# A change to a kernel

A Trainium2 kernel in raw Bass. Each change is traced through the code before it is run; then its result is given, and at the end why.

## The inputs

From the reference program:

~~~python
D_MODEL = 1024
BATCH = 1
SEQ = 256
DEPTH = 1
MEM_LEN = 256
MEM_HEADS = 4
MEM_HEAD_DIM = D_MODEL // MEM_HEADS
A_HEADS = 8
A_HEAD_DIM = 64
A_WIDTH = A_HEADS * A_HEAD_DIM
MOBA_BLOCK = 256
MOBA_TOPK = 3
B_HEADS = 4
B_QK_DIM = 64
B_V_DIM = 2 * B_QK_DIM
B_QK_WIDTH = B_HEADS * 2 * B_QK_DIM
B_WIDTH = B_HEADS * B_V_DIM
MIX_WIDTH = A_WIDTH + B_WIDTH
IN_WIDTH = 3 * A_WIDTH + 2 * B_QK_WIDTH + B_WIDTH
IN_SPLITS = [A_WIDTH, 2 * A_WIDTH, 3 * A_WIDTH, 3 * A_WIDTH + B_QK_WIDTH, 3 * A_WIDTH + 2 * B_QK_WIDTH]
N_ATT_HEADS = A_HEADS + B_HEADS
REL_BUCKETS = 32
REL_MAX_DIST = 128
D_FF = -(-8 * D_MODEL // (3 * 256)) * 256
Q_BLOCK = 128
EPS = 1e-6
NEG_INF = -1e30
DEPTH_2 = 2
N_A = DEPTH_2 // 2
N_B = DEPTH_2 - N_A
N_MEM = 256
HEAD_DIM = 64
RWKV_HEADS = 12
RWKV_DIM = RWKV_HEADS * HEAD_DIM
MEM_DIM = MEM_HEADS * HEAD_DIM
MIX_WIDTH_2 = RWKV_DIM + MEM_DIM
DECAY_LORA = 64
AAA_LORA = 64
MV_LORA = 32
GATE_LORA = 128
A_IN = RWKV_IN + MEM_DIM
MLA_HEADS = 12
def setup_inputs(seed=0):
    out = dict(first_inputs(seed))
    for name, value in second_inputs(seed + 1).items():
        if name != "x":
            out[name + "_2"] = value
    return out
def setup_inputs(seed=0):
    import zlib
    import numpy as np
    out = dict(_drawn_inputs(seed))
    spreads = {}
    factors = {'moba_out_g': 3.377,
     'diff_subln_g': 3.821,
     'cross_norm_g': 8.0,
     'mem_norm_g': 8.0,
     'ffn_norm_g': 3.448,
     'mem_norm_g_2': 8.0,
     'a_norm1_g_2': 2.951,
     'a_aaa_bias_2': 3.092,
     'a_lnx_g_2': 6.161,
     'a_lnx_b_2': 4.619,
     'a_norm2_g_2': 3.496,
     'kv_norm_g_2': 8.0,
     'kv_latent_g_2': 8.0,
     'b_norm1_g_2': 8.0,
     'b_q_norm_g_2': 8.0,
     'b_norm2_g_2': 4.796,
     'final_norm_g_2': 2.857}
    for name, (base, spread) in spreads.items():
        noise = np.random.default_rng([zlib.crc32(name.encode()), seed]).standard_normal(out[name].shape)
        drawn = base * np.exp(spread * noise) if base else spread * noise
        out[name] = __import__('jax').numpy.asarray(drawn.astype(out[name].dtype))
    for name, factor in factors.items():
        out[name] = (out[name] * factor).astype(out[name].dtype)
    return out
~~~

## The kernel

This version passes the check below. Parts that the changes do not touch are left out, as marked.

~~~python
import math
import numpy as np
import concourse.bass as bass
from concourse import mybir
F32 = mybir.dt.float32
F32R = mybir.dt.float32r
I32 = mybir.dt.int32
ACT = mybir.ActivationFunctionType
ALU = mybir.AluOpType
AX = mybir.AxisListType
P = 128
S = 256
NT = S // P
D = 1024
KT = D // P
# ... lines 16 to 19 left out
HUGE = 3e38
EPS = 1e-6
LNX_EPS = 64e-5
RING = 4
UNIT = 2048
AHEAD = 3
A_HEADS, B_HEADS, MEM_HEADS, RW_HEADS, MLA_HEADS = 8, 4, 4, 12, 12
# ... lines 27 to 36 left out
class Signal:
    def __init__(self, nc, name, step=1, **stages):
        self.sem, self.step = nc.alloc_semaphore(name), step
        self.first, self.count, at = {}, stages, 0
        for stage, n in stages.items():
            self.first[stage] = at
            at += n
    def at(self, stage, n):
        assert 0 <= n < self.count[stage], (stage, n)
        return self.sem, self.step * (self.first[stage] + n + 1)
    def all(self, stage):
        return self.at(stage, self.count[stage] - 1)
# ... lines 49 to 51 left out
    def at(self, chain, n):
        return self.chains[chain].at("all", n)
    def all(self, chain):
        return self.chains[chain].all("all")
    def of(self, chain):
        return self.chains[chain].sem
class Steps:
    def __init__(self, nc, engine, name):
        self.engine, self.sem, self.n = engine, nc.alloc_semaphore(name), 0
    def mark(self, instruction):
        instruction.then_inc(self.sem, 1)
        self.n += 1
        return self.n
    def so_far(self):
        return self.sem, self.n
# ... lines 67 to 128 left out
GAINS = {n: (i, name, w) for i, (n, name, w) in enumerate((
    ("lambda", "diff_lambda", 256), ("moba", "moba_out_g", 512), ("sub", "diff_subln_g", P), ("lat", "kv_latent_g_2", 256),
    ("q", "b_q_norm_g_2", 512)))}
CHANNEL_GAINS = {n: (KT * i, name) for i, (n, name) in enumerate((
    ("mix", "mix_norm_g"), ("cross", "cross_norm_g"), ("ffn0", "ffn_norm_g"), ("final", "final_norm_g"), ("n1", "a_norm1_g_2"),
    ("ffn1", "a_norm2_g_2"), ("kv", "kv_norm_g_2"), ("b1", "b_norm1_g_2"), ("ffn2", "b_norm2_g_2"),
    ("last", "final_norm_g_2"), ("mem", "mem_norm_g"), ("mem2", "mem_norm_g_2")))}
ATTENTIONS = {"a": (8, 1, True), "b": (4, 2, True), "c": (4, 1, False), "m0": (4, 1, False), "m1": (4, 1, False),
              "l": (12, 1, True)}
def by_tile(channels):
    return channels.rearrange("p k (u t) -> p k u t", t=P)
def backwards(channels):
    return by_tile(channels)[:, :, :, ::-1]
LATENT_TURNS = [("k", 0, 2), ("k", 1, 7), ("k", 2, 2), ("k", 3, 4), ("k", 4, 2), ("k", 5, 5), ("q", 0, 4), ("q", 1, 2), ("q", 2, 5),
# ... lines 143 to 149 stand in the diff
    def __init__(self, nc, t, out_dram, total_units):
        self.nc, self.t, self.out_dram = nc, t, out_dram
        self.units, self.of = schedule()
        self.total_units = total_units
        self.signals()
        self.memory()
    def signals(self):
# ... lines 157 to 159 left out
        iters = {n: a[0] for n, a in att.items()}
        turns = {n: len(g) for n, g in TURNS.items()}
# ... lines 162 to 186 left out
        self.rstd_done = Signal(nc, "inverse_rms", **norms)
# ... lines 188 to 206 left out
        self.ch_hi = Signal(nc, "channels_hi", **turns)
        self.ch_lo = Signal(nc, "channels_lo", **turns)
# ... lines 209 to 219 left out
        self.mem_normed = Signal(nc, "memory_rows_normed", mem=2)
# ... lines 221 to 231 left out
        self.ht_a = Signal(nc, "heads_by_act", mk0=1, mk1=1, m1=1, l=6)
        self.qk = Signal(nc, "logits_made", **heads)
        self.maxed = Signal(nc, "logits_maxed", **heads)
        self.exped = Signal(nc, "exps", **heads)
        self.inverse = Signal(nc, "inverse_sums", **iters)
# ... lines 237 to 244 stand in the diff
        self.rw_signals()
    def rw_signals(self):
        nc = self.nc
        self.bias_made = nc.alloc_semaphore("bias_lines_made")
        self.line_kept = nc.alloc_semaphore("bias_lines_kept")
        self.pe_once = Signal(nc, "pe_products", mixcols=1, cols=1, up=12, squares=1, gate=3, norms=3, rk=3)
        self.pool_once = Signal(nc, "pool_made", ident=1, half=1, ones=2, blocks=1, less=2, sig0=1, reset=1, causal=1, k_rot=2)
# ... lines 252 to 254 left out
        self.dve_once = Signal(nc, "dve_made", neg=1, mixcols=1, table=1, lam=3, masks=6, cols=3, scans=6, nrm=2,
# ... lines 256 to 289 left out
    def work(self, name, kb, shape, dtype=F32):
        size = 4 * int(np.prod(shape[1:]))
        assert kb * KB + size <= self.arena_size, (name, kb * KB + size, self.arena_size)
        return self.nc.alloc_sbuf_tensor_at(name, shape, dtype, offset=int(self.arena + kb * KB))
    def memory(self):
# ... lines 295 to 301 left out
        at = nc.sbuf_base + (-nc.sbuf_base) % 64
# ... lines 303 to 313 left out
        self.ident, self.minus_half = self.sb("ident", [P, P]), self.sb("minus_half", [P, 16])
        self.cols = self.sb("cols", [P, 64])
        self.row_rstd = self.sb("row_inverse_rms", [P, 8, 2])
        self.rstd2 = self.sb("rstd2", [P, 16])
        self.stats, self.lamb = self.sb("stats", [P, 4, 8]), self.sb("lambda_", [P, 8])
# ... lines 319 to 321 left out
        self.lnx_eps, self.unit = self.sb("lnx_eps", [P, 1]), self.sb("unit", [P, C])
# ... lines 323 to 329 left out
        work = self.work
        self.ptbuf = work("weights_t", 83, [P, 2 * 512])[:, :]
        self.lbuf = work("logits", 87, [P, 2, 384])
        self.ebuf = work("exps", 90, [P, 3 * 512])[:, :]
        self.diag_at = work("inverse_rms_diagonals", 92, [P, 4, P])
        self.bank = [nc.alloc_psum_tensor(f"bank{b}", [P, 512], F32)[:, :] for b in range(8)]
# ... lines 336 to 339 left out
        self.line, self.bias = work("bias_lines", 32, [NH, RL]), work("bias", 64, [P, NH, 384])
        self.proj = work("proj", 40, [P, NT, 2 * 512])
        self.mem1 = work("mem_rows", 16, [P, NT, D])
        self.wide_masks = work("wide_masks", 0, [P, 13, P])
        self.vector_rows = work("vector_rows", 7, [P, P])
        self.lprod = work("lambda_product", 7.5, [P, 2, 64])
        self.qT = [work("qT_a", 8, [P, 4, S]), work("qT_b", 48, [P, 4, S])]
        self.kT = [work("kT_a", 12, [P, 4, S]), work("kT_b", 52, [P, 4, S])]
        self.gain_rows = work("gain_rows", 6.5, [P, P])
# ... lines 349 to 355 stand in the diff
        self.mem1_squares = work("mem1_squares", 24, [P, NT, D])
        self.cross_v, self.mem_squares = work("cross_v", 16, [P, NT, D]), work("mem_squares", 0, [P, NT, D])
        self.mem2, self.mem2_squares = work("mem2_rows", 56, [P, NT, D]), work("mem2_squares", 44, [P, NT, D])
        self.cross_kT = work("cross_kT", 8, [P, KT, S])
        self.cqT = work("cross_qT", 48, [P, KT, S])
        self.mem_kT = [work(f"mem_kT_{n}", 4 * n, [P, 2, S]) for n in range(2)]
# ... lines 362 to 371 left out
        self.kk, self.lr = work("removal_key", 68, [P, RWB, S]), work("learning_rate", 74, [P, RWB, S])
# ... lines 373 to 383 left out
        self.kb = [work("key_rows_0", 54, [P, RW]), work("key_rows_1", 57, [P, RW]), in_channels("key_rows_2", 12.25, [P, RW])]
# ... lines 385 to 435 left out
    def rstd_cols(self, stage):
        if stage in ROW_NORMS:
            return self.row_rstd[:, ROW_NORMS.index(stage), :]
        return self.ch_rstd[:, CH_NORMS.index(stage), 0:2]
# ... lines 440 to 446 left out
    def attention(self, tag):
        n, step, bias = ATTENTIONS[tag]
        spans = (P, S) if bias else (S, S)
        dv = {"b": P, "c": 256}.get(tag, 64)
        return n, step, spans, (0, spans[0]), sum(spans), dv
    def in_turn(self, tag, i):
        n, step, _ = ATTENTIONS[tag]
# ... lines 454 to 456 left out
    def logit_operands(self, tag, h, tok, k):
        span = self.attention(tag)[2][tok]
        t0 = tok * P
        if tag == "c":
            return self.cqT[:, 2 * h + k, t0:t0 + P], self.cross_kT[:, 2 * h + k, 0:span]
        if tag == "l":
            return self.q96[:, h, t0:t0 + P], self.k96[:, h, 0:span]
        q, kt = {"m0": (self.qmT, self.mem_kT[0]), "m1": (self.qmT1, self.mem_kT[1]), "a": (self.qT[0], self.kT[0]),
                 "b": (self.qT[1], self.kT[1])}[tag]
        p0 = 64 * (h % 2)
        return q[p0:p0 + 64, h // 2, t0:t0 + P], kt[p0:p0 + 64, h // 2, 0:span]
# ... lines 468 to 478 left out
        at, w = {"a": (0, 64), "b": (512, P), "c": (0, 256), "l": (0, 64)}.get(tag, (RW, 64))
# ... lines 480 to 482 left out
    def exps(self, tag, j):
        n, step, _, _, total, _ = self.attention(tag)
        size, slot = 384 if total == 384 else 512, j % (4 if step == 2 or tag == "l" else 2)
        return self.ebuf[:, slot * size:slot * size + total]
# ... lines 487 to 499 left out
    def scale_of(self, tag):
        return {"c": 0.0625, "l": float(QK) ** -0.5}.get(tag, 0.125)
# ... lines 502 to 539 left out
def tensor_program(k):
    nc, PE, bank, ident = k.nc, k.nc.tensor, k.bank, k.ident[:, :]
    def matmul(out, lhs, rhs, start, stop):
        return nc.tensor.matmul(out, lhs, rhs, start=start, stop=stop)
# ... lines 544 to 546 left out
    def turns(stage, groups, *after):
        for sem, value in after:
            PE.wait_ge(sem, value)
        for n in groups:
            tok, k0, m = TURNS[stage][n]
            b = bank[k.turn_bank(stage, n)]
            for j in range(m):
                t = nc.tensor.transpose(b[:, j * P:(j + 1) * P], k.turn_source(stage, tok, k0 + j), ident)
            t.then_inc(k.turned.sem, 1)
# ... lines 556 to 558 left out
        if (stage, n, low) not in known:
# ... lines 560 to 562 left out
        if (stage, part, kk, low) not in known:
# ... lines 564 to 572 left out
        for tok in range(NT):
# ... lines 574 to 587 left out
        low, w = PASSES[p_]
# ... lines 589 to 615 left out
    def channel_block(out, u, cols, k0, n, pitch, x, start, stop, turned=None, split=None):
        s = u % RING
        for p_, (low, w) in enumerate(PASSES):
# ... lines 619 to 627 left out
    def channel_product(name, i, x, turned=None, split=None, between=None):
        u, k0, n = k.of[name][i]
        _, _, _, _, _, width, pitch = k.units[u]
        first, final, tiles = i == 0, i == len(k.of[name]) - 1, width // P
        PE.wait_ge(k.lo_done, u + 1)
        for m_ in range(tiles):
            m = channel_block(k.product_block(name, m_), u, m_ * P, k0, n, pitch, x, first and m_ % 2 == 0,
                              final and m_ % 2 == 1, turned, split)
            if final and m_ == 1 and tiles == 4:
                m.then_inc(k.blocks.sem, 1)
            if m_ == tiles - 1:
                m.then_inc(k.used, 1)
            if between is not None:
                between(m_)
    def channel_job(name, x, turned=None, split=None):
        for i in range(len(k.of[name])):
            channel_product(name, i, x, turned, split)
# ... lines 645 to 665 left out
    def heads_turned(stage, blocks, banks=(4, 5, 6, 7), freed=()):
        for n in range(0, len(blocks), 4):
# ... lines 668 to 670 left out
            for j, (src, rows) in enumerate(blocks[n:n + 4]):
                m = nc.tensor.transpose(b[0:rows, j * P:(j + 1) * P], src, ident)
            m.then_inc(k.ht_turned.sem, 1)
    def column_blocks(src, c0, n):
        return [(src[:, tok, c0 + b * P:c0 + (b + 1) * P], P) for b in range(n) for tok in range(NT)]
    def attention(tag, between=None, after=0):
# ... lines 677 to 691 stand in the diff
                        PE.wait_ge(*(k.maxed if bias else k.exped).at(tag, h - 2))
                for tok in range(NT):
                    for h in (h0, h0 + 1):
                        lhs, rhs = k.logit_operands(tag, h, tok, 0)
                        m = matmul(bank[4 + h % 2][:, off[tok]:off[tok] + spans[tok]], lhs, rhs, True, True)
                        if tok == NT - 1:
                            m.then_inc(k.qk.sem, 1)
            if 1 <= i <= n:
                e = k.exps(tag, (i - 1) * step)
                b = bank[6 + (i - 1) % 2]
                PE.wait_ge(*(k.inverse.at(tag, i - 1) if step == 2 else k.exped.at(tag, i - 1)))
                if i >= 3:
                    PE.wait_ge(*k.pt.at(tag, i - 3))
                for c in range(0, total, P):
                    m = nc.tensor.transpose(b[:, c:c + P], e[:, c:c + P], ident)
                m.then_inc(k.e_turned.sem, 1)
            if 2 <= i < n + 2:
                j_ = i - 2
                b, pt = bank[k.values_bank(tag, j_)], k.ptbuf[:, (j_ % 2) * 512:(j_ % 2) * 512 + total]
                PE.wait_ge(*k.pt.at(tag, j_))
# ... lines 712 to 719 left out
                m.then_inc(k.pv.sem, 1)
# ... lines 721 to 736 left out
    X, M, L, Q = (k.XH, k.XL), (k.MH, k.ML), (k.LH, k.LL), (k.QH, k.QL)
    PE.wait_ge(*k.pool_once.at("ident", 0))
    warm(18, 4)
    PE.wait_ge(k.io_mix, 16)
    nc.tensor.transpose(bank[3][:, 0:KT], k.gain_rows[0:KT, :], k.ident[0:KT, 0:KT]).then_inc(k.pe_once.sem, 1)
# ... lines 742 to 751 left out
    PE.wait_ge(*k.x_gained.all("mix"))
    PE.wait_ge(*k.x_kept.all("mix"))
# ... lines 754 to 756 left out
    unit = one_unit(beside, {n: X if n[0] == "i" else M for n in beside}, "in0", {"ck0": "mem"})
    unit()
    kept("in1")
    def beside_a(i):
        if i == 4:
# ... lines 762 to 766 left out
            nc.tensor.transpose(bank[3][:, P:P + n], k.gain_rows[0:n, :], k.ident[0:n, 0:n]).then_inc(k.pe_once.sem, 1)
        if i < 7:
            unit()
        if i == 4:
            PE.wait_ge(*k.dve_once.at("cols", 1))
# ... lines 772 to 776 left out
    PE.wait_ge(*k.pt.all("a"))
    PE.wait_ge(*k.o.all("a"))
    PE.wait_ge(*k.x_gained.all("mem"))
    def beside_b(i):
        unit()
        if i in (0, 3):
            unit()
    attention("b", beside_b)
    PE.wait_ge(*k.maxed.all("b"))
    PE.wait_ge(*k.pt.all("b"))
    kept("cv1")
    turns("mixed", (0, 1), k.normed.all("moba"))
    turns("mixed", (2, 3), k.normed.all("sub"))
    channel_job("out0", k.OC["mixed"], "mixed")
    turns("mem2", (0, 1, 2, 3), (k.io_mem[1], 16))
    PE.wait_ge(*k.o.all("b"))
    channel_job("out1", k.OC["mixed"])
    PE.wait_ge(*k.x_gained.all("mem2"))
    PE.wait_ge(*k.added.at("cross", 1))
    channel_product("cq0", 0, X, split=("cross", 0))
    channel_product("cq0", 1, X, split=("cross", 0))
    PE.wait_ge(*k.added.at("cross", 3))
    channel_product("cq1", 0, X)
    mean_squares("cross")
    channel_product("cq1", 1, X)
    unit = one_unit(["kv_m0", "kv_m1"], {"kv_m0": M, "kv_m1": M}, "cq0", {"kv_m0": "mem2"})
# ... lines 803 to 820 stand in the diff
    def feed_forward(n):
        name, stage = f"ff{n}", f"ffn{n}"
        def gates_and_values(pair, i):
            u, k0, nk = k.of[name][2 * pair + i]
            par = pair % 2
            PE.wait_ge(k.lo_done, u + 1)
            for j in range(2):
                for c in range(2):
                    m = channel_block(bank[2 * par + j][:, c * S:(c + 1) * S], u, 256 * j + P * c, k0, nk, 512, X,
# ... lines 830 to 922 left out
        for sem, value in freed:
            PE.wait_ge(sem, value)
        rows = k.kcat if which == "k" else k.qr
        for j, (h, tok) in enumerate((h, tok) for h in (2 * pair, 2 * pair + 1) for tok in range(NT)):
# ... lines 927 to 953 left out
    def way_out(kk, blocks, first=False, final=False):
        i, at = divmod(kk, 4)
# ... lines 956 to 980 left out
        _, _, spans, off, total, _ = k.attention("l")
# ... lines 982 to 1032 left out
        for tok in range(NT):
# ... lines 1034 to 1047 left out
    nc, PE, bank, ident = k.nc, k.nc.tensor, k.bank, k.ident[:, :]
# ... lines 1049 to 1160 left out
        elif piece in ("values", "rhs"):
# ... lines 1162 to 1255 left out
def vector_program(k):
    nc, V, bank = k.nc, k.nc.vector, k.bank
# ... lines 1258 to 1265 left out
    def low_part(u, n):
        s, cols = u % RING, slice(n * UNIT // 4, (n + 1) * UNIT // 4)
        assert split["n"] == u
        V.wait_ge(k.hi_done, u + 1)
        low = V.tensor_tensor(k.w_lo[:, s, cols], k.w_raw[:, s, cols], k.w_hi[:, s, cols].bitcast(F32), ALU.subtract)
# ... lines 1271 to 1275 left out
        for tok in range(NT):
# ... lines 1277 to 1280 left out
    def channels_lo(stage, turns):
        hi, low = k.turn_target(stage)
        for n in turns:
            tok, k0, m = TURNS[stage][n]
            cols = (slice(None), slice(k0, k0 + m), slice(tok * P, (tok + 1) * P))
            V.wait_ge(*k.ch_hi.at(stage, n))
            V.tensor_tensor(low[cols], k.turned_blocks(stage, n), hi[cols].bitcast(F32), ALU.subtract).then_inc(k.ch_lo.sem, 1)
    def gained(stage, n, rows):
        tok, k0, m = TURNS[stage][n]
# ... lines 1290 to 1293 left out
    def gained_lo(stage, n, rows):
        hi, low = k.turn_target(stage)
        tok, k0, m = TURNS[stage][n]
        cols = (slice(None), slice(k0, k0 + m), slice(tok * P, (tok + 1) * P))
# ... lines 1298 to 1338 left out
        hi, low = k.split_target(stage, part)
        V.wait_ge(*k.x_hi.at(stage, KT * part + b))
        V.scalar_tensor_tensor(out=low[:, b, :], in0=k.x[:, b, :], scalar=k.split_gain(stage, part, b), in1=hi[:, b, :].bitcast(F32),
                               op0=ALU.mult, op1=ALU.subtract).then_inc(k.x_lo.sem, 1)
# ... lines 1343 to 1380 left out
    def attention(tag, between=None, finish=None):
        n, step, spans, off, total, dv = k.attention(tag)
        bias = ATTENTIONS[tag][2]
        def stat(j):
            return k.stats[:, j % 4, :]
        def inverse(i):
            h = i * step
            for j in range(h, h + step):
                V.wait_ge(*k.exped.at(tag, j))
# ... lines 1390 to 1392 left out
            if step == 1:
                r.then_inc(k.inverse.sem, 1)
                return
            V.wait_ge(*k.dve_once.all("lam"))
            V.wait_ge(*k.dve.so_far())
            k.dve.mark(V.tensor_scalar(stat(h + 1)[:, 6:8], stat(h + 1)[:, 4:6], k.lamb[:, 5:6], None, ALU.mult))
            E, E1 = k.exps(tag, h), k.exps(tag, h + 1)
            for tok in range(NT):
                a, z = off[tok], off[tok] + spans[tok]
                V.wait_ge(*k.dve.so_far())
                k.dve.mark(V.tensor_scalar(E1[:, a:z], E1[:, a:z], stat(h + 1)[:, 6 + tok:7 + tok], None, ALU.mult))
                V.wait_ge(*k.dve.so_far())
# ... lines 1405 to 1408 left out
            r.then_inc(k.inverse.sem, 1)
        def maxima(heads):
            for h in heads:
                V.wait_ge(*k.qk.at(tag, h))
                b, scale = bank[4 + h % 2], k.scale_of(tag)
                if h >= 4 and step == 1:
                    V.wait_ge(*k.o.at(tag, h - 4))
                if bias:
                    if h >= 2:
                        V.wait_ge(*k.exped.at(tag, h - 2))
# ... lines 1419 to 1422 left out
                    for tok in range(NT):
                        cols = slice(off[tok], off[tok] + spans[tok])
                        r = V.tensor_tensor_reduce(out=k.lbuf[:, h % 2, cols], in0=b[:, cols], in1=k.head_bias(tag, h)[:, cols],
                                                   scale=-scale, scalar=HUGE, op0=ALU.add, op1=ALU.min,
                                                   accum_out=stat(h)[:, tok:tok + 1])
                        if tok == 0:
                            k.dve.mark(r)
                    r.then_inc(k.maxed.sem, 1)
                    continue
                for tok in range(NT):
                    r = V.tensor_reduce(out=stat(h)[:, tok:tok + 1], in_=b[:, off[tok]:off[tok] + spans[tok]], axis=AX.X,
# ... lines 1434 to 1445 stand in the diff
                inverse(i)
            if 1 <= i <= n and step == 1:
                inverse(i - 1)
            if 2 <= i < n + 2 and step == 1:
                j = i - 2
                V.wait_ge(*k.pv.at(tag, j))
                V.wait_ge(*k.inverse.at(tag, j))
                V.tensor_tensor(k.head_out(tag, j), bank[k.values_bank(tag, j)][:, 0:NT * dv].rearrange("p (t d) -> p t d", t=NT),
                                stat(j)[:, 4:6].unsqueeze(2).to_broadcast((P, NT, dv)), ALU.mult).then_inc(k.o.sem, 1)
# ... lines 1455 to 1479 left out
    V.tensor_tensor(k.w_lo[:, 0, 0:1024], k.w_raw[:, 0, 0:1024], k.w_hi[:, 0, 0:1024].bitcast(F32), ALU.subtract).then_inc(k.first_lo, 1)
    V.wait_ge(k.hi_done, 1)
    V.tensor_tensor(k.w_lo[:, 0, 1024:UNIT], k.w_raw[:, 0, 1024:UNIT], k.w_hi[:, 0, 1024:UNIT].bitcast(F32),
                    ALU.subtract).then_inc(k.lo_done, 1)
# ... lines 1484 to 1487 left out
    V.tensor_tensor(k.tab_lo[:, :], k.tab[:, :], k.tab_hi[:, :].bitcast(F32), ALU.subtract).then_inc(k.dve_once.sem, 1)
# ... lines 1489 to 1499 left out
    V.tensor_reduce(out=k.lamb[:, 0:2], in_=k.lprod[:, :, :], axis=AX.X, op=ALU.add).then_inc(k.dve_once.sem, 1)
# ... lines 1501 to 1504 left out
    unit = one_unit(["in2", "in3", "in4", "in5", "ck0", "ck1", "cv0", "cv1"],
                    lambda name: (heads_kept if name in BY_CHANNELS else rows_of)(name))
    unit()
    def beside_a(i):
        if i == 4:
# ... lines 1510 to 1513 left out
            V.wait_ge(*k.pe_once.at("cols", 0))
            n = KT * len(CHANNEL_GAINS)
            V.tensor_copy(k.cols[:, 0:ROWS_LOADED], bank[3][:, 0:ROWS_LOADED]).then_inc(k.dve_once.sem, 1)
            V.tensor_copy(k.gcols[:, KT:n], bank[3][:, P + KT:P + n]).then_inc(k.dve_once.sem, 1)
            V.wait_ge(*k.dve_once.at("cols", 1))
# ... lines 1519 to 1537 left out
    def head_norm(i):
        V.wait_ge(*k.gain_loaded("sub"))
        for tok in range(NT):
            rows = k.xn[:, tok, 512 + P * i:640 + P * i]
            V.wait_ge(*k.rstd_done.at("sub", 2 * i + tok))
            V.scalar_tensor_tensor(out=rows, in0=rows, scalar=k.rstd2[:, 2 * i + tok:2 * i + tok + 1], in1=k.gain_of("sub"),
                                   op0=ALU.mult, op1=ALU.mult).then_inc(k.normed.sem, 1)
    attention("b", beside_b, head_norm)
    channels_lo("mixed", (0, 1, 2, 3))
    residual_job("out0", 0)
    gained_split("mem2", k.MG)
# ... lines 1549 to 1551 left out
    sum_blocks("cross")
    heads_kept("cq0")
    mean_squares("cross")
    product("cq1", 0)
    product("cq1", 1)
    heads_kept("cq1")
    def memory_values(name):
        n = int(name[-1])
        for tok in range(NT):
            V.wait_ge(*k.rows_a.at(name, tok))
# ... lines 1562 to 1569 stand in the diff
    def feed_forward(n):
        name, stage = f"ff{n}", f"ffn{n}"
        R = k.R[:, 0:1, :].to_broadcast((P, 2, S))
        def pairs(b):
            return bank[b][:, :].rearrange("p (k t) -> p k t", k=2)
        for pair in range(NPAIR):
# ... lines 1576 to 1594 left out
            V.tensor_tensor(k.HL[:, par, :, :], k.values[:, par, :, :], k.HH[:, par, :, :].bitcast(F32),
                            ALU.subtract).then_inc(k.hid_lo.sem, 1)
# ... lines 1597 to 1609 left out
        V.scalar_tensor_tensor(out=k.x[:, b, :], in0=k.x[:, b, :], scalar=k.gain_cols("final", b), in1=k.R[:, 0, :], op0=ALU.mult,
                               op1=ALU.mult).then_inc(k.x1.sem, 1)
# ... lines 1612 to 1614 left out
    V.wait_ge(*k.dve.so_far())
# ... lines 1616 to 1618 left out
    V.wait_ge(*k.dve.so_far())
    k.dve.mark(V.tensor_scalar(around, angle, 1.0 / (2 * math.pi), magic, ALU.mult, ALU.add))
    V.wait_ge(*k.dve.so_far())
    k.dve.mark(V.tensor_scalar(around, around, magic, None, ALU.subtract))
    src = angle
    for part in (6.28125, 0.0019350051879882812, 2 * math.pi - 6.28125 - 0.0019350051879882812):
        V.wait_ge(*k.dve.so_far())
        k.dve.mark(V.scalar_tensor_tensor(out=red, in0=around, scalar=-part, in1=src, op0=ALU.mult, op1=ALU.add))
# ... lines 1627 to 1654 left out
        for tok in range(NT):
# ... lines 1656 to 1690 left out
    def latent_attention():
        _, _, spans, off, total, _ = k.attention("l")
        high, low = k.OC["bmix"]
        def stat(j):
            return k.stats[:, j % 4, :]
        for i in range(MLA_HEADS + 4):
            if i < MLA_HEADS:
# ... lines 1698 to 1702 left out
                for tok in range(NT):
                    cols = slice(off[tok], off[tok] + spans[tok])
                    r = V.tensor_tensor_reduce(out=k.lbuf[:, i % 2, cols], in0=bank[4 + i % 2][:, cols], in1=k.causal[:, cols],
                                               scale=-k.scale_of("l"), scalar=HUGE, op0=ALU.add, op1=ALU.min,
                                               accum_out=stat(i)[:, tok:tok + 1])
# ... lines 1708 to 1712 left out
            if 1 <= i <= MLA_HEADS:
# ... lines 1714 to 1717 left out
                E = k.exps("l", j)
                for tok in range(NT):
                    cols = slice(off[tok], off[tok] + spans[tok])
# ... lines 1721 to 1747 left out
    nc, V, bank, sh = k.nc, k.nc.vector, k.bank, k.sh
    rB, kB = sh[:, 0:RWB, :], sh[:, RWB:2 * RWB, :]
    kk, lr, cs, ar = k.kk, k.lr, k.cs, k.ar
# ... lines 1751 to 1758 left out
        at = SHIFTED.index(b)
# ... lines 1760 to 1788 left out
        V.tensor_tensor_scan(out=cs[:, b, :, :].rearrange("p c t -> p (c t)"), data0=k.reset[:, :, :].rearrange("p c t -> p (c t)"),
                             data1=k.sig[:, b, :, :].rearrange("p c t -> p (c t)"), initial=0.0, op0=ALU.mult,
                             op1=ALU.add).then_inc(k.dve_once.sem, 1)
# ... lines 1792 to 1802 left out
        V.scalar_tensor_tensor(out=kk[:, b, :], in0=kB[:, b, :], scalar=k.col("a_k_k_2", b),
                               in1=bank[4 + b // 2][:, b % 2 * S:(b % 2 + 1) * S], op0=ALU.mult, op1=ALU.mult).then_inc(k.dve_once.sem, 1)
# ... lines 1805 to 1830 left out
        k.dve.mark(V.scalar_tensor_tensor(out=removals(half), in0=of_chunks(kk, half), scalar=-1.0, in1=decays(k.down, half, 0),
                                          op0=ALU.mult, op1=ALU.mult))
# ... lines 1833 to 1928 left out
        elif piece in ("rhs", "u") and n >= 2:
# ... lines 1930 to 1957 left out
    V, made = k.nc.vector, k.bank[5][made_side(n, 1), 0:RWB * C].rearrange("p (b v) -> p b v", b=RWB)
# ... lines 1959 to 1966 left out
def scalar_program(k):
    nc, A, bank = k.nc, k.nc.scalar, k.bank
# ... lines 1969 to 1978 left out
    def squares(stage, rows, width, junk=None):
        for tok in range(NT):
            A.activation((k.xn if junk is None else junk)[:, tok, 0:width], rows[:, tok, 0:width], ACT.Square,
                         scale=float(width) ** -0.5, accum_out=k.rstd_cols(stage)[:, tok:tok + 1]).then_inc(k.squares.sem, 1)
    def channels_hi(stage, turns):
        high, _ = k.turn_target(stage)
        for n in turns:
            tok, k0, m = TURNS[stage][n]
            A.wait_ge(*k.turned.at(stage, n))
            A.activation(high[:, k0:k0 + m, tok * P:(tok + 1) * P],
                         k.turned_blocks(stage, n), ACT.Copy).then_inc(k.ch_hi.sem, 1)
    def gained_hi(stage, gained, groups=(0, 1, 2, 3)):
        high, _ = k.turn_target(stage)
        for n in groups:
            tok, k0, m = TURNS[stage][n]
            cols = (slice(None), slice(k0, k0 + m), slice(tok * P, (tok + 1) * P))
# ... lines 1995 to 2000 left out
    def rows_of(name):
# ... lines 2002 to 2004 left out
        if norm is not None:
            A.wait_ge(*k.rstd_done.all(norm))
        for c in range(0, width, 512):
            w = min(512, width - c)
            A.activation(k.job_rows(name, 1)[:, c:c + w], bank[banks[per + c // 512]][:, 0:w], ACT.Copy,
                         scale=1.0 if norm is None else k.rstd_cols(norm)[:, 1:2]).then_inc(k.rows_a.sem, 1)
    def heads_kept(name):
        A.wait_ge(*k.blocks.at(name, 0))
        A.activation(k.job_heads(name, 0), k.product_bank(name, 0).rearrange("p (k t) -> p k t", k=2), ACT.Copy).then_inc(k.kept_a.sem, 1)
# ... lines 2014 to 2016 left out
        elif name not in BY_CHANNELS:
# ... lines 2018 to 2022 left out
    def split_hi(stage, part, b):
        high, _ = k.split_target(stage, part)
        A.activation(high[:, b, :], k.x[:, b, :], ACT.Copy, scale=k.split_gain(stage, part, b)).then_inc(k.x_hi.sem, 1)
# ... lines 2026 to 2036 left out
    def broadcast(stage):
        n = 2 if stage == "n1" else 1
        A.wait_ge(*k.r_made.all(stage))
        A.activation(k.R[:, 0:n, :], bank[7][:, 0:n * S].rearrange("p (k t) -> p k t", k=n), ACT.Copy).then_inc(k.r_kept.sem, 1)
    def heads_copied(stage, n, dst, rows=P):
        A.wait_ge(*k.ht_turned.at(stage, n))
        A.activation(dst, bank[k.heads_bank(stage, n)][0:rows, :].rearrange("p (k t) -> p k t", k=2), ACT.Copy).then_inc(k.ht_a.sem, 1)
    def attention(tag, between=None, finish=None):
        n, step, spans, off, total, dv = k.attention(tag)
        bias = ATTENTIONS[tag][2]
        def exponentials(heads):
            for h in heads:
                L = k.lbuf[:, h % 2, 0:total] if bias else bank[4 + h % 2][:, 0:total]
                E, stat = k.exps(tag, h), k.stats[:, h % 4, :]
                A.wait_ge(*k.maxed.at(tag, h))
                if step == 1 and h >= 2:
                    A.wait_ge(*k.e_turned.at(tag, h - 2))
                if step == 2 and h // 2 >= 2:
                    A.wait_ge(*k.e_turned.at(tag, h // 2 - 2))
# ... lines 2056 to 2062 stand in the diff
                e.then_inc(k.exped.sem, 1)
        for i in range(n + 2 + (finish is not None)):
            exponentials(k.in_turn(tag, i)[0])
            if 1 <= i <= n:
                A.wait_ge(*k.e_turned.at(tag, i - 1))
                if i >= 3:
                    A.wait_ge(*k.pv.at(tag, i - 3))
                at = ((i - 1) % 2) * 512
                made, kept = bank[6 + (i - 1) % 2][:, 0:total], k.ptbuf[:, at:at + total]
                if tag == "b":
                    made, kept = made.rearrange("p (c t) -> p c t", t=P)[:, :, ::-1], kept.rearrange("p (c t) -> p c t", t=P)
                A.activation(kept, made, ACT.Copy).then_inc(k.pt.sem, 1)
            exponentials(k.in_turn(tag, i)[1])
            if 2 <= i < n + 2 and step == 2:
                A.wait_ge(*k.pv.at(tag, i - 2))
                A.activation(k.head_out(tag, i - 2), bank[2 + i % 2][:, 0:NT * dv].rearrange("p (t d) -> p t d", t=NT),
                             ACT.Copy).then_inc(k.o.sem, 1)
            if finish is not None and i >= 3:
                finish(i - 3)
            if between is not None and i < n + 2:
                between(i)
# ... lines 2084 to 2100 left out
    A.activation(k.w_hi[:, 0, 0:1024], k.w_raw[:, 0, 0:1024], ACT.Copy).then_inc(k.first_hi, 1)
    A.wait_ge(k.loaded[0], 16)
    A.activation(k.w_hi[:, 0, 1024:UNIT], k.w_raw[:, 0, 1024:UNIT], ACT.Copy).then_inc(k.hi_done, 1)
# ... lines 2104 to 2107 left out
    A.activation(k.tab_hi[:, :], k.tab[:, :], ACT.Copy).then_inc(k.act_once.sem, 1)
    A.activation(k.hot_r[:, :], k.hot[:, :], ACT.Copy, scale=8.0).then_inc(k.act_once.sem, 1)
    for n, (tok, k0, m) in enumerate(TURNS["mix"]):
        A.activation(k.x[:, k0:k0 + m, tok * P:(tok + 1) * P], bank[4 + n][:, :].rearrange("p (k t) -> p k t", k=m),
                     ACT.Copy).then_inc(k.x_kept.sem, 1)
# ... lines 2113 to 2116 left out
    A.activation(k.line[:, :], bank[2][0:NH, 0:RL], ACT.Copy).then_inc(k.line_kept, 1)
# ... lines 2118 to 2122 left out
    for tag, h0, h1 in (("a", 0, A_HEADS), ("b", A_HEADS, NH)):
        for tile, (at, n) in enumerate(((P, P), (0, S))):
            skew = bass.AP(k.toep.tensor, at + h0 * RL, [[1, P], [RL, h1 - h0], [1, n]])
            nc.scalar.dma_start(k.bias[:, h0:h1, tile * P:tile * P + n], skew).then_inc(k.io_bias[tag], 16)
# ... lines 2127 to 2129 left out
    A.activation(k.lamb[:, 2:4], k.lamb[:, 0:2], ACT.Exp).then_inc(k.act_once.sem, 1)
    unit = one_unit(["in2", "in3", "in4", "in5", "ck0", "ck1", "cv0", "cv1"], kept_of)
    unit()
    def beside_a(i):
# ... lines 2134 to 2138 left out
        if i == 5:
            for tok in range(NT):
                A.wait_ge(*k.rstd_done.at("mem", tok))
                A.activation(k.mem1[:, tok, :], k.mem1[:, tok, :], ACT.Copy,
                             scale=k.rstd_cols("mem")[:, tok:tok + 1]).then_inc(k.mem_normed.sem, 1)
# ... lines 2144 to 2152 left out
    def head_norm(i):
        A.wait_ge(*k.o.at("b", i))
        for tok in range(NT):
            at = slice(512 + P * i, 640 + P * i)
            A.activation(k.mem_squares[:, tok, at], k.xn[:, tok, at], ACT.Square, scale=float(P) ** -0.5,
                         accum_out=k.rstd2[:, 2 * i + tok:2 * i + tok + 1]).then_inc(k.squares.sem, 1)
    attention("b", beside_b, head_norm)
    channels_hi("mixed", (0, 1, 2, 3))
    residual_job("out0", 0)
    A.wait_ge(k.io_mem[1], 16)
    gained_hi("mem2", k.MG)
    product("out1", 0)
    product("out1", 1)
    squares("mem2", k.mem2, D, k.mem2_squares)
# ... lines 2167 to 2173 left out
    def memory_keys(name):
        n = int(name[-1])
        A.wait_ge(*k.rstd_done.all("mem2"))
        for tok in range(NT):
            A.wait_ge(*(k.tok0.at(name, 0) if tok == 0 else (k.used, k.of[name][-1][0] + 1)))
# ... lines 2179 to 2188 stand in the diff
        name, stage = f"ff{n}", f"ffn{n}"
        for pair in range(NPAIR):
            par, u = pair % 2, k.of[name][2 * pair][0]
            hi(u + AHEAD)
            hi(u + 1 + AHEAD)
# ... lines 2194 to 2200 left out
            A.activation(k.HH[:, par, :, :], k.values[:, par, :, :], ACT.Copy).then_inc(k.hid_hi.sem, 1)
# ... lines 2202 to 2204 left out
    for b in range(KT):
        A.activation(k.sq["n1_2"][:, b, :], k.x[:, b, :], ACT.Square, scale=k.gain_cols("final", b)).then_inc(k.ch_squares.sem, 1)
# ... lines 2207 to 2263 left out
    def latent_attention():
        _, _, spans, off, total, _ = k.attention("l")
        for i in range(MLA_HEADS + 3):
            if i < MLA_HEADS:
# ... lines 2268 to 2270 left out
                for tok in range(NT):
                    cols = slice(off[tok], off[tok] + spans[tok])
                    e = A.activation(k.exps("l", i)[:, cols], k.lbuf[:, i % 2, cols], ACT.Exp, bias=k.stats[:, i % 4, tok:tok + 1],
                                     scale=-1.0, accum_out=k.stats[:, i % 4, 2 + tok:3 + tok])
# ... lines 2275 to 2289 left out
                A.activation(k.OC["bmix"][0][:, n, :], bank[2 + n % 2][:, 0:S], ACT.Copy).then_inc(k.pair_hi.sem, 1)
# ... lines 2291 to 2302 left out
    for half in range(2):
        A.wait_ge(*k.last_turned.at("last", half))
        A.activation(k.xn[:, 1, 512 * half:512 * half + 512], bank[2 + half][:, :], ACT.Copy,
                     scale=k.rstd_cols("last")[:, 1:2]).then_inc(k.last_rows_a.sem, 1)
def recurrence_scalar(k, attention, product, hi, split):
    A, bank, sh = k.nc.scalar, k.bank, k.sh
# ... lines 2309 to 2324 left out
    for b in range(RWB):
        A.wait_ge(*k.pe_once.at("up", 2 * b))
        A.activation(k.sig[:, b, :, 1:C + 1], bank[4 + b % 2][:, 0:S].rearrange("p (c t) -> p c t", c=NC), ACT.Sigmoid,
                     bias=k.col("a_decay_bias_2", b)).then_inc(k.act_once.sem, 1)
# ... lines 2329 to 2418 left out
    A = k.nc.scalar
# ... lines 2420 to 2436 left out
        for tok in range(NT):
            power(stage, tok, k.rstd_cols(stage)[:, tok:tok + 1], EPS)
    def diagonals(stage, j, rstd):
        for tok in range(NT):
# ... lines 2441 to 2523 left out
        for tok in range(NT):
# ... lines 2525 to 2556 left out
    for tok in range(NT):
# ... lines 2558 to 2571 left out
        cols = slice(512 * half, 512 * half + 512)
        for tok, rows in enumerate((k.last_rows_v, k.last_rows_a)):
# ... lines 2574 to 2608 left out
    return np.stack(masks, axis=1).astype(np.float32)
# ... lines 2610 to 2659 left out
~~~

## The check

Each version is built for the chip and then run in the instruction-level simulator with its race detector on. The run must end, and the outputs must be finite and agree with the reference within bounds. A version can fail by a data race, a semaphore race, a deadlock, NaN or inf, wrong values, a read of memory that it has not written, or a refusal by the build. The simulator fills memory that was never written with NaN and refuses most reads of bytes that still belong to an earlier tile. The race detector takes semaphore waits and drains, with what follows from them, as order. Queue order serves between TensorE's matmuls and transposes, except in the row-tile case below; on another engine it does not order a compute instruction's write after an earlier compute instruction's read, whatever the distance. It also counts as data races, when nothing orders them, two engines on one PSUM bank and 32-partition quadrant, reads included; two matmuls from different row tiles of one tiling mode into one bank and quadrant; and two Pool instructions in which different Q7 cores both read or both write the same 16 partitions, the cores being counted from each operand's start partition. A wait on an engine's compute instruction covers its earlier compute instructions. Most reads of SBUF or PSUM bytes last written under another tensor's name are refused, padding included.

## Change 1, to the kernel above

~~~diff
--- before.py
+++ after.py
@@ -143,7 +143,7 @@
                 ("q", 3, 4), ("q", 4, 6), ("q", 5, 7)]
 QUERY_PARTS = [(0, 5), (5, 10), (10, 12)]
 FULL = [(0, 0, 4), (1, 0, 4), (0, 4, 4), (1, 4, 4)]
-TURNS = {"mix": FULL, "mem": FULL, "mixed": FULL, "mem2": FULL, "oc": FULL, "lat": [(0, 0, 2), (1, 0, 2)],
+TURNS = {"mix": FULL, "mem": FULL, "mixed": FULL, "mem2": FULL, "lat": [(0, 0, 2), (1, 0, 2)],
          "qlat": [(0, 0, 4), (1, 0, 4)], "bmix": [(0, 6, 2), (1, 6, 2)]}
 SPLITS = {"cross": 1, "ffn0": 1, "n1": 1, "ffn1": 1, "kvb": 2, "ffn2": 1}
 class Kernel:
@@ -237,8 +237,10 @@
         self.e_turned = Signal(nc, "exps_turned", **iters)
         self.pt = Signal(nc, "weights_t", **iters)
         self.pv = Signal(nc, "values_weighed", **iters)
-        self.o = Signal(nc, "heads_out", **iters)
-        self.weighed = Signal(nc, "exps_normed", l=MLA_HEADS)
+        self.o = Signal(nc, "heads_out", **{**iters, "c": 0})
+        self.weighed = Signal(nc, "exps_normed", c=4, l=MLA_HEADS)
+        self.cross_hi = Signal(nc, "cross_heads_hi", c=4)
+        self.cross_lo = Signal(nc, "cross_heads_lo", c=4)
         self.pair_made = Signal(nc, "head_pairs_made", l=MLA_HEADS // 2)
         self.pair_hi = Signal(nc, "head_pairs_hi", l=MLA_HEADS // 2)
         self.pair_lo = Signal(nc, "head_pairs_lo", l=MLA_HEADS // 2)
@@ -349,7 +351,8 @@
         self.MH, self.ML = work("mem_channels_hi", 24, [P, KT, S], F32R), work("mem_channels_lo", 32, [P, KT, S], F32R)
         self.MG = work("mem_channels_gained", 32, [P, KT, S])
         self.OC = {n: (work(f"{n}_channels_hi", kb, [P, KT, S], F32R), work(f"{n}_channels_lo", kb + 8, [P, KT, S], F32R))
-                   for n, kb in (("mixed", 64), ("oc", 8), ("bmix", 33))}
+                   for n, kb in (("mixed", 64), ("bmix", 33))}
+        self.OC["oc"] = (work("oc_channels_hi", 40, [P, KT, S], F32R), work("oc_channels_lo", 72, [P, KT, S], F32R))
         self.OC["amix"] = (work("amix_channels_hi", 36, [P, KT, S], F32R), work("amix_channels_lo", 60, [P, KT, S], F32R))
         self.sq = {n: work(f"squares_{n}", kb, [P, KT, S]) for n, kb in (
             ("cross", 0), ("ffn0", 24), ("n1", 8), ("n1_2", 16), ("ffn1", 8), ("kvb", 24), ("ffn2", 24), ("last", 24))}
@@ -677,15 +680,7 @@
         n, step, spans, off, total, dv = k.attention(tag)
         bias = ATTENTIONS[tag][2]
         for i in range(n + 2 + after):
-            if i < n and tag in ("c", "l"):
-                if i >= 2:
-                    PE.wait_ge(*(k.maxed if bias else k.exped).at(tag, i - 2))
-                for tok in range(NT):
-                    for kk in range(2 if tag == "c" else 1):
-                        lhs, rhs = k.logit_operands(tag, i, tok, kk)
-                        m = matmul(bank[4 + i % 2][:, off[tok]:off[tok] + spans[tok]], lhs, rhs, kk == 0, tag != "c" or kk == 1)
-                m.then_inc(k.qk.sem, 1)
-            elif i < n and (step == 2 or i % 2 == 0):
+            if i < n and (step == 2 or i % 2 == 0):
                 h0 = i * step
                 for h in (h0, h0 + 1):
                     if h >= 2:
@@ -803,18 +798,51 @@
     unit()
     kept("cq1")
     PE.wait_ge(*k.ms_kept.all("cross"))
-    attention("c", lambda i: unit() if i else None)
-    PE.wait_ge(*k.exped.all("c"))
-    PE.wait_ge(*k.pt.all("c"))
-    turns("oc", (0, 1, 2, 3), k.o.all("c"))
+    def cross_logits(h):
+        if h >= 2:
+            PE.wait_ge(*k.exped.at("c", h - 2))
+        for tok in range(NT):
+            for kk in range(2):
+                lhs, rhs = k.logit_operands("c", h, tok, kk)
+                m = matmul(bank[4 + h % 2][:, tok * S:(tok + 1) * S], lhs, rhs, kk == 0, kk == 1)
+        m.then_inc(k.qk.sem, 1)
+    def cross_exps_turned(h):
+        PE.wait_ge(*k.weighed.at("c", h))
+        if h >= 2:
+            PE.wait_ge(*k.pt.at("c", h - 2))
+        e = k.exps("c", h)
+        for c in range(0, NT * S, P):
+            m = nc.tensor.transpose(bank[6 + h % 2][:, c:c + P], e[:, c:c + P], ident)
+        m.then_inc(k.e_turned.sem, 1)
+    def cross_values(h):
+        PE.wait_ge(*k.pt.at("c", h))
+        if h >= 2:
+            PE.wait_ge(*k.cross_lo.at("c", h - 2))
+        pt = k.ptbuf[:, (h % 2) * 512:(h % 2) * 512 + NT * S].rearrange("p (t j c) -> p t j c", t=NT, j=2)
+        for b in range(2):
+            for j in range(2):
+                m = matmul(bank[2 + h % 2][:, b * S:(b + 1) * S].rearrange("p (t c) -> p t c", t=NT),
+                           k.cross_v[:, j, 256 * h + P * b:256 * h + P * (b + 1)], pt[:, :, j, :], j == 0, j == 1)
+        m.then_inc(k.pv.sem, 1)
+    for i in range(5):
+        if i < 4:
+            cross_logits(i)
+        if i:
+            cross_exps_turned(i - 1)
+        if i >= 2:
+            cross_values(i - 2)
+        if 1 <= i < 4:
+            unit()
     kept("kv_m0")
     kept("kv_m1")
+    PE.wait_ge(*k.exped.all("c"))
     for n in range(2):
-        PE.wait_ge(*k.ch_hi.at("oc", n))
-        PE.wait_ge(*k.ch_lo.at("oc", n))
         heads_turned(f"mk{n}", [(k.mk_rows[n][:, tok, b * P:(b + 1) * P], P) for b in range(2) for tok in range(NT)], (4 + n,))
-    PE.wait_ge(*k.o.all("c"))
-    channel_job("co0", k.OC["oc"], "oc")
+    cross_values(3)
+    PE.wait_ge(*k.cross_lo.at("c", 1))
+    channel_product("co0", 0, k.OC["oc"])
+    PE.wait_ge(*k.cross_lo.at("c", 3))
+    channel_product("co0", 1, k.OC["oc"])
     channel_job("co1", k.OC["oc"])
     PE.wait_ge(*k.ht_a.all("mk0"))
     PE.wait_ge(*k.ht_a.all("mk1"))
@@ -1434,12 +1462,7 @@
                                         op=ALU.max, negate=True)
                     k.dve.mark(r)
                 V.wait_ge(*k.dve.so_far())
-                if tag == "c":
-                    V.wait_ge(*k.rstd_done.all("cross"))
-                    r = V.tensor_tensor(stat(h)[:, 0:2], stat(h)[:, 0:2], k.rstd_cols("cross"), ALU.mult)
-                else:
-                    r = V.tensor_scalar(stat(h)[:, 0:2], stat(h)[:, 0:2], scale, None, ALU.mult)
-                r.then_inc(k.maxed.sem, 1)
+                V.tensor_scalar(stat(h)[:, 0:2], stat(h)[:, 0:2], scale, None, ALU.mult).then_inc(k.maxed.sem, 1)
         for i in range(n + 2 + (finish is not None)):
             maxima(k.in_turn(tag, i)[0])
             if i < n and step == 2:
@@ -1562,8 +1585,40 @@
             V.tensor_scalar(k.mem_v[n][:, tok, :], bank[tok][:, 256:512], k.rstd_cols("mem2")[:, tok:tok + 1], None,
                             ALU.mult).then_inc(k.rows_v.sem, 1)
     unit = one_unit(["kv_m0", "kv_m1"], memory_values)
-    attention("c", lambda i: unit())
-    channels_lo("oc", (0, 1, 2, 3))
+    def cross_maxima(h):
+        stat = k.stats[:, h, :]
+        V.wait_ge(*k.qk.at("c", h))
+        for tok in range(NT):
+            k.dve.mark(V.tensor_reduce(out=stat[:, tok:tok + 1], in_=bank[4 + h % 2][:, tok * S:(tok + 1) * S], axis=AX.X, op=ALU.max,
+                                       negate=True))
+        V.wait_ge(*k.dve.so_far())
+        V.wait_ge(*k.rstd_done.all("cross"))
+        V.tensor_tensor(stat[:, 0:2], stat[:, 0:2], k.rstd_cols("cross"), ALU.mult).then_inc(k.maxed.sem, 1)
+    def cross_exps_normed(h):
+        stat, E = k.stats[:, h, :], k.exps("c", h)
+        V.wait_ge(*k.exped.at("c", h))
+        V.reciprocal(stat[:, 4:6], stat[:, 2:4]).then_inc(k.inverse.sem, 1)
+        V.wait_ge(*k.inverse.at("c", h))
+        for tok in range(NT):
+            cols = slice(tok * S, (tok + 1) * S)
+            r = V.tensor_scalar(E[:, cols], E[:, cols], stat[:, 4 + tok:5 + tok], None, ALU.mult)
+            if tok == 0:
+                k.dve.mark(r)
+        r.then_inc(k.weighed.sem, 1)
+    def cross_heads_lo(h):
+        high, low = k.OC["oc"]
+        V.wait_ge(*k.cross_hi.at("c", h))
+        V.tensor_tensor(low[:, 2 * h:2 * h + 2, :], bank[2 + h % 2][:, :].rearrange("p (k t) -> p k t", k=2),
+                        high[:, 2 * h:2 * h + 2, :].bitcast(F32), ALU.subtract).then_inc(k.cross_lo.sem, 1)
+    for i in range(7):
+        if i < 4:
+            cross_maxima(i)
+        if 1 <= i < 5:
+            cross_exps_normed(i - 1)
+        if i >= 3:
+            cross_heads_lo(i - 3)
+        if i < 5:
+            unit()
     residual_job("co0", 0)
     residual_job("co1", 4)
     sum_blocks("ffn0")
@@ -2056,7 +2111,7 @@
                 for tok in range(NT):
                     e = A.activation(E[:, off[tok]:off[tok] + spans[tok]], L[:, off[tok]:off[tok] + spans[tok]], ACT.Exp,
                                      bias=stat[:, tok:tok + 1],
-                                     scale=-1.0 if bias else k.rstd_cols("cross")[:, tok:tok + 1] if tag == "c" else k.scale_of(tag),
+                                     scale=-1.0 if bias else k.scale_of(tag),
                                      accum_out=stat[:, 2 + tok:3 + tok])
                     if tok == 0:
                         k.act.mark(e)
@@ -2179,10 +2234,40 @@
             A.activation(k.mk_rows[n][:, tok, :], bank[tok][:, 0:256], ACT.Copy,
                          scale=k.rstd_cols("mem2")[:, tok:tok + 1]).then_inc(k.rows_a.sem, 1)
     unit = one_unit(["kv_m0", "kv_m1"], memory_keys)
-    attention("c", lambda i: unit())
-    channels_hi("oc", (0, 1, 2, 3))
+    def cross_exps(h):
+        E, stat = k.exps("c", h), k.stats[:, h, :]
+        A.wait_ge(*k.maxed.at("c", h))
+        if h >= 2:
+            A.wait_ge(*k.e_turned.at("c", h - 2))
+        for tok in range(NT):
+            cols = slice(tok * S, (tok + 1) * S)
+            e = A.activation(E[:, cols], bank[4 + h % 2][:, cols], ACT.Exp, bias=stat[:, tok:tok + 1],
+                             scale=k.rstd_cols("cross")[:, tok:tok + 1], accum_out=stat[:, 2 + tok:3 + tok])
+            if tok == 0:
+                k.act.mark(e)
+        e.then_inc(k.exped.sem, 1)
+    def cross_exps_kept(h):
+        A.wait_ge(*k.e_turned.at("c", h))
+        if h >= 2:
+            A.wait_ge(*k.pv.at("c", h - 2))
+        at = (h % 2) * 512
+        A.activation(k.ptbuf[:, at:at + NT * S], bank[6 + h % 2][:, :], ACT.Copy).then_inc(k.pt.sem, 1)
+    def cross_heads_hi(h):
+        A.wait_ge(*k.pv.at("c", h))
+        A.activation(k.OC["oc"][0][:, 2 * h:2 * h + 2, :], bank[2 + h % 2][:, :].rearrange("p (k t) -> p k t", k=2),
+                     ACT.Copy).then_inc(k.cross_hi.sem, 1)
+    for i in range(5):
+        if i < 4:
+            cross_exps(i)
+        if i:
+            cross_exps_kept(i - 1)
+        if i >= 3:
+            cross_heads_hi(i - 3)
+        unit()
     for n in range(2):
         heads_copied(f"mk{n}", 0, k.mem_kT[n][:, :, :])
+    cross_heads_hi(2)
+    cross_heads_hi(3)
     residual_job("co0", 0)
     residual_job("co1", 4)
     def feed_forward(n):
~~~

### Trace

1. The diff, hunk by hunk.
- `TURNS` loses `"oc"`, so `turned`, `ch_hi` and `ch_lo` have no such stage.
- `o` gets `c=0`; `weighed` gets `c=4` before `l`; `cross_hi` and `cross_lo` are new, 4 each.
- `OC["oc"]` moves from 8/16 KiB to 40 (hi) and 72 (lo).
- PE `attention` loses its `c`/`l` branch. New PE code: `cross_logits` (banks 4, 5), `cross_exps_turned` (6, 7), `cross_values` (2, 3), then `co0` in two products.
- Vector: `cross_maxima`, `cross_exps_normed`, `cross_heads_lo`, 7 trips with 5 `unit()` calls.
- Scalar: `cross_exps`, `cross_exps_kept`, `cross_heads_hi`, 5 trips, with heads 2 and 3 after the `mk` copies.

2. Semaphore values. The merge `{**iters, "c": 0}` keeps the key order, so later `o` stages begin four lower, and the four `c` increments are gone too. `weighed` for `l` starts at 4, after four increments from `cross_exps_normed`. Stage `c` of `inverse`, `e_turned`, `pt`, `pv`, `qk`, `maxed` and `exped` still gets one increment per head, four each. No printed line left over calls `k.o.all("c")`. The counts close.

3. Layout of the new product. `cross_exps_turned` puts block c of E at column c, so `ptbuf` is [key, (t, j, c)] with j the key block. `pt[:, :, j, :]` is [128, 2, 128], 256 columns. The stationary operand `k.cross_v[:, j, 256*h + P*b : ...]` is [128 keys, 128 channels]. The output is [channel, 256 tokens] at columns 256b of one bank, matching `[:, 2*h:2*h+2, :]`. Both operands are SBUF and the output is one PSUM bank.

4. Do the start flags lose a sum? Order is (b0,j0,start), (b0,j1), (b1,j0,start), (b1,j1). The Trainium skill's PSUM page says a start clears bits over the whole bank, not data. The second start comes when b0 is complete, and (b1,j1) adds only at b1's freshly set columns. The same holds for `cross_logits`, token by token. Sums are right.

5. Scaling. The exponentials take bias -max·rstd and scale rstd, as in the removed branch. Sums land in `stat[:, 2:4]`, the reciprocal in 4:6, and E is multiplied per query row before being turned. This equals scaling the output afterwards, so values agree up to rounding.

6. First trips for deadlock. PE made kv unit 0 before the loop.
- i=0: PE logits 0. Vector maxima 0, unit 0. Scalar exps 0, unit 0.
- i=1: PE logits 1, then turn 0 on `weighed` 0. Vector reaches that after maxima 1 and before its unit 1, and `exped` 0 came from Scalar's trip 0. PE then runs unit 1, which Vector's and Scalar's unit 1 need. Scalar's `cross_exps_kept(0)` needs only turn 0.

7. Middle trip i=3. PE logits 3 need `exped` 1. Turn 2 needs `weighed` 2 (Vector trip 3, before its `cross_heads_lo(0)`) and `pt` 0. Values 1 need `pt` 1 from Scalar's trip 2, then unit 3 runs. Scalar: exps 3 on `maxed` 3, kept 2 on turn 2, `cross_heads_hi(0)` on `pv` 0 from PE's trip 2. Vector's `cross_heads_lo(0)` follows. No cycle.

8. Last trips. PE i=4: turn 3 on `weighed` 3 and `pt` 1; values 2 on `pt` 2 and `cross_lo` 0. Scalar i=4: kept 3, then hi 1 on `pv` 1. Scalar's `heads_copied` for `mk0` and `mk1` precedes hi 2; PE issues those turns before `cross_values(3)`, needing only `kept` and `exped`. Values 3 need `pt` 3 and `cross_lo` 1 (Vector trip 4). Then hi 2, hi 3, lo 2, lo 3 and `co0` product 1. This ends.

9. Are the `unit()` calls enough? The earlier list of 8 jobs is served on PE by 1 + 7 + 8 = 16 calls, two per job. Two kv jobs need 4: PE makes 1 + 3, Vector and Scalar 5. The removed code made 6, so surplus calls were already accepted. The body of `one_unit` is left out.

10. Banks 4 to 7. Logits h wait `exped(h-2)`, which through `maxed` also covers Vector's read. Banks 6 and 7 wait `pt(h-2)`. The `mk` turns enter 4 and 5 after `exped.all("c")`, the last readers of heads 2 and 3. The removed `ch_hi`/`ch_lo` waits protected turned `oc` blocks that no longer exist; removed `pt.all` is covered by `cross_values(3)` waiting `pt` 3.

11. Banks 2 and 3. `cross_values(0)` follows `kept("cq1")`. Scalar reads, raises `cross_hi`, Vector reads, raises `cross_lo`, and values h wait `cross_lo(h-2)`. Could `co0` product 0 overwrite head 2 or 3 with only `cross_lo` 1 met? The `out0`/`out1` pattern, with `o.all("b")` only before `out1` and the b values in banks 2 and 3, indicates that `0` jobs use banks 0 and 1. `kept("kv_m1")` frees those. `co1` comes after `cross_lo` 3. The mapping itself is left out.

12. Does product 0 read only ready channels? A unit of 2048 columns at width 512 holds four k blocks, so product 0 takes 0 to 3, heads 0 and 1, finished by `cross_lo` 1. Product 1 takes 4 to 7 after `cross_lo` 3.

13. SBUF placement. Each `oc` tensor is 8 KiB. Hi is 40–48: clear of ML (32–40), `cqT` (48–56) and `cross_kT` (8–16). It overlaps `proj` and `mem2_squares` (44–52). Scalar's junk squares are ordered by its later wait on `rstd_done.all("mem2")` in `memory_keys`, before `cross_heads_hi(0)`. Lo is 72–80, over the mixed low channels, whose PE reads precede `pv` 0 and so Vector's write. It stops short of `ptbuf` at 83. Where `mk_rows` and `mem_v` lie is not printed.

14. E, `ptbuf` and stats. Exps h wait `e_turned(h-2)`, and that PE read followed Vector's in-place write by `weighed`. `ptbuf` waits `pv(h-2)`. The four stat rows are distinct per head. Vector waits its own `dve` count before the multiply and `inverse` before reading 4:6, as the skill's warning about same-engine read-after-write demands.

15. Weighing. No fault found in the printed lines. The riskiest new access is PE reusing banks 2 and 3 in `cross_values`, closed by `k.cross_lo.at("c", h - 2)`; next is the oc high tensor at 40 KiB, whose unseen neighbours leave some doubt. The forecast is that the check passes.

Verdict before the run: it passes the check (chance of passing: 80 in 100).

### Result

The version passed the check. It also gave the right result on a Trainium2 chip.

## Why change 1 passed

A near version deadlocked:

~~~text
DeadlockException: Deadlock detected!
simulate(): machine quiescent with 21 timeline(s) still parked — deadlock:
  Core 0: DVE waits for PE, PE waits for DVE.
  Core 0: DVE is stuck at I-10721 (EventSemaphore, just before kernel.py:1476): values_weighed (Sem175) is 17 and must be >= 18. PE I-4417 (Matmult, kernel.py:546) would add 1, but comes 3 instructions after I-4414, where PE is stuck; 6 more instructions would add to it.
  Core 0: PE is stuck at I-4414 (Matmult, kernel.py:546): heads_out (Sem176) is 13 and must be >= 17. DVE I-10722 (TensorTensor, kernel.py:1476) would add 1, but comes 1 instruction after I-10721, where DVE is stuck; 6 more instructions would add to it.
[cut]
~~~

From that version to this one:

~~~diff
--- before.py
+++ after.py
@@ -238,5 +238,5 @@
         self.pt = Signal(nc, "weights_t", **iters)
         self.pv = Signal(nc, "values_weighed", **iters)
-        self.o = Signal(nc, "heads_out", **iters)
+        self.o = Signal(nc, "heads_out", **{**iters, "c": 0})
         self.weighed = Signal(nc, "exps_normed", c=4, l=MLA_HEADS)
         self.cross_hi = Signal(nc, "cross_heads_hi", c=4)
~~~

Four heads of stage `c` no longer increment `heads_out`. The new Vector code raises `weighed`, `inverse` and `cross_lo`, and Scalar raises `cross_hi`. `Signal` gives each stage a fixed first value from the declared counts, so a stage with no increments must be declared with 0, or left out, where a later stage of the same signal is waited for. The line `self.o = Signal(nc, "heads_out", **{**iters, "c": 0})` does that.

The near version declared `**iters`, with `c` at 4. Stages `a` and `b` give 8 + 4 = 12 real increments. The first head of the next attention brings the semaphore to 13, and the passing version waits for 13. The near version counted 8 + 4 + 4 + 1 = 17. Its message shows this: `heads_out` "is 13 and must be >= 17" at PE I-4414.

`values_weighed` still gets four `c` increments, so its 17 is 16 plus one head. DVE I-10721 needs 18 from PE I-4417, behind the stuck I-4414, and DVE I-10722 sits behind I-10721. The rule comes from the code (`at` is `self.first[stage] + n + 1`), and the message confirms its numbers. That the stuck stage is `m0` is likely; the message does not name it. The new banks are ordered by code too: `cross_values` waits `k.cross_lo.at("c", h - 2)` before reusing bank 2 or 3.

The trace in hindsight. The forecast was right. Step 2 decided it: it saw that later `o` stages begin four lower and that the four `c` increments are gone too, which is exactly the difference from the deadlocked version. Recounted: 12 against 16 before the next stage. Step 11 inferred from the `out0`/`out1` pattern that `co0` stays off banks 2 and 3; step 9 rested on the left-out body of `one_unit`; step 13 left the places of `mk_rows` and `mem_v` open. The pass settles all three for this build in the simulator, and the right result on the chip agrees.

To carry over. When a stage is moved to its own code and stops incrementing a semaphore whose later targets are offsets over declared stage counts, check that its declared count equals the increments still made, and recompute the first target of the next stage.
